# Start-up phase rewritten: modulation by column blocks on the PE, and the first projection of four token tiles accumulated inside that loop

A Trainium2 kernel in Tile, reviewed for correctness before it was run.

## The reference

~~~python
import jax, jax.numpy as jnp
from jax import lax
import numpy as np
D_MODEL = 1024
BATCH = 1
SEQ = 128
DEPTH = 2
DEC_BATCH = 1
DEC_SEQ = 1024
PAST_LEN = 256
GRID_W = 64
HEAD_DIM = 64
FOURIER_GROUPS = 4
FOURIER_GROUP_W = 64
FOURIER_W = FOURIER_GROUPS * FOURIER_GROUP_W
RET_HEADS = 4
RET_DK = 64
RET_DV = 64
RET_QK_W = RET_HEADS * RET_DK
RET_W = RET_HEADS * RET_DV
RET_CHUNK = 128
ATT_Q_HEADS = 8
ATT_KV_HEADS = 2
ATT_GROUP = ATT_Q_HEADS // ATT_KV_HEADS
ATT_W = ATT_Q_HEADS * HEAD_DIM
ATT_KV_W = ATT_KV_HEADS * HEAD_DIM
WINDOW = 128
ATT_BLOCK = 128
N_BRANCH = 3
ROPE_BASE = 10000.0
EPS = 1e-6
SPLITS = (FOURIER_W, FOURIER_W, RET_QK_W, RET_QK_W, RET_W, RET_W,
          ATT_W, ATT_KV_W, ATT_KV_W, ATT_W, N_BRANCH * D_MODEL)
IN_W = sum(SPLITS)
kernel_name = 'hybrid_fourier_retention_swa_diffusion_step'
F32 = jnp.float32
def rms_norm(x, g):
    xf = x.astype(F32)
    y = xf * lax.rsqrt(jnp.mean(xf * xf, axis=-1, keepdims=True) + EPS)
    return (y * g.astype(F32)).astype(x.dtype)
def split_columns(u):
    parts = []
    start = 0
    for w in SPLITS:
        parts.append(u[..., start:start + w])
        start += w
    return parts
def axial_rope(x):
    n = x.shape[1]
    rows = n // GRID_W
    row = jnp.repeat(jnp.arange(rows), GRID_W)
    col = jnp.tile(jnp.arange(GRID_W), rows)
    quarter = HEAD_DIM // 4
    half = HEAD_DIM // 2
    inv = ROPE_BASE ** (-jnp.arange(quarter, dtype=F32) / quarter)
    def rot(xp, pos):
        ang = pos.astype(F32)[:, None] * inv[None, :]
        cos = jnp.cos(ang)[None, :, None, :]
        sin = jnp.sin(ang)[None, :, None, :]
        x1, x2 = xp[..., :quarter], xp[..., quarter:]
        return jnp.concatenate([x1 * cos - x2 * sin, x1 * sin + x2 * cos], axis=-1)
    xf = x.astype(F32)
    return jnp.concatenate([rot(xf[..., :half], row), rot(xf[..., half:], col)], axis=-1).astype(x.dtype)
def fourier_mix(f):
    b, t, _ = f.shape
    fg = f.astype(F32).reshape(b, t, FOURIER_GROUPS, FOURIER_GROUP_W)
    return jnp.fft.fftn(fg, axes=(1, 3), norm='ortho').real.reshape(b, t, FOURIER_W).astype(f.dtype)
def retention_scan(q, k, v, log_gamma, s0):
    b, t, h, _ = q.shape
    dv = v.shape[-1]
    nc = t // RET_CHUNK
    def chunks(a):
        return jnp.moveaxis(a.astype(F32).reshape(b, nc, RET_CHUNK, h, a.shape[-1]), 1, 0)
    i = jnp.arange(RET_CHUNK, dtype=F32)
    diff = i[:, None] - i[None, :]
    intra = jnp.where(diff[None] >= 0,
                      jnp.exp(jnp.maximum(diff, 0.0)[None] * log_gamma[:, None, None]), 0.0)
    read = jnp.exp((i[:, None] + 1.0) * log_gamma[None, :])
    write = jnp.exp((RET_CHUNK - 1.0 - i)[:, None] * log_gamma[None, :])
    carry_decay = jnp.exp(RET_CHUNK * log_gamma)
    def step(s, qkv):
        qc, kc, vc = qkv
        att = jnp.einsum('bihd,bjhd->bhij', qc, kc) * intra
        o = (jnp.einsum('bhij,bjhe->bihe', att, vc)
             + jnp.einsum('bihd,bhde->bihe', qc, s) * read[None, :, :, None])
        s = carry_decay[None, :, None, None] * s + jnp.einsum(
            'bjhd,bjhe->bhde', kc * write[None, :, :, None], vc)
        return s, o
    s_fin, o = lax.scan(step, s0.astype(F32), (chunks(q), chunks(k), chunks(v)))
    return jnp.moveaxis(o, 0, 1).reshape(b, t, h, dv), s_fin
def bidir_retention(q, k, v, ret_logit, s0_f, s0_b):
    lg = jax.nn.log_sigmoid(ret_logit.astype(F32))
    of, sf = retention_scan(q, k, v, lg[0], s0_f)
    ob, sb = retention_scan(q[:, ::-1], k[:, ::-1], v[:, ::-1], lg[1], s0_b)
    return of + ob[:, ::-1], jnp.stack([sf, sb], axis=1)
def softmax_with_sink(logits, sink):
    s = jnp.broadcast_to(sink.astype(F32)[:, :, None, None], logits.shape[:-1] + (1,))
    p = jax.nn.softmax(jnp.concatenate([logits, s], axis=-1), axis=-1)
    return p[..., :-1]
def context_attention(q, k, v, sink):
    b, l = q.shape[:2]
    nb = l // ATT_BLOCK
    scale = HEAD_DIM ** -0.5
    qb = jnp.moveaxis(q.reshape(b, nb, ATT_BLOCK, ATT_KV_HEADS, ATT_GROUP, HEAD_DIM), 1, 0)
    kf = k.astype(F32)
    vf = v.astype(F32)
    def one(qblk):
        logits = jnp.einsum('bqkgd,bskd->bkgqs', qblk.astype(F32), kf) * scale
        p = softmax_with_sink(logits, sink)
        return jnp.einsum('bkgqs,bskd->bqkgd', p, vf)
    o = lax.map(one, qb)
    return jnp.moveaxis(o, 0, 1).reshape(b, l, ATT_W).astype(q.dtype)
def latent_attention(q, k, v, k_ctx, v_ctx, sink):
    b, n = q.shape[:2]
    blk = ATT_BLOCK
    nb = n // blk
    scale = HEAD_DIM ** -0.5
    qb = q.astype(F32).reshape(b, nb, blk, ATT_KV_HEADS, ATT_GROUP, HEAD_DIM)
    pad = ((0, 0), (blk, blk), (0, 0), (0, 0))
    kp = jnp.pad(k.astype(F32), pad)
    vp = jnp.pad(v.astype(F32), pad)
    band = jnp.arange(nb)[:, None] * blk + jnp.arange(3 * blk)[None, :]
    kb = kp[:, band]
    vb = vp[:, band]
    qpos = jnp.arange(nb)[:, None] * blk + jnp.arange(blk)[None, :]
    kpos = band - blk
    valid = ((jnp.abs(qpos[:, :, None] - kpos[:, None, :]) <= WINDOW)
             & (kpos[:, None, :] >= 0) & (kpos[:, None, :] < n))
    loc = jnp.einsum('bnqkgd,bnskd->bnkgqs', qb, kb) * scale
    loc = jnp.where(valid[None, :, None, None], loc, -jnp.inf)
    ctx = jnp.einsum('bnqkgd,blkd->bnkgql', qb, k_ctx.astype(F32)) * scale
    p = softmax_with_sink(jnp.concatenate([loc, ctx], axis=-1), sink)
    o = (jnp.einsum('bnkgqs,bnskd->bnqkgd', p[..., :3 * blk], vb)
         + jnp.einsum('bnkgql,blkd->bnqkgd', p[..., 3 * blk:], v_ctx.astype(F32)))
    return o.reshape(b, n, ATT_W).astype(q.dtype)
def trunk_layer(x, cvec, w_mod, b_mod, g_pre, g_post, w_in, w_four, ret_logit, ret_gn,
                attn_sink, w_pa, w_pb, w_pc, w_out, k_ctx=None, v_ctx=None, s_ctx=None):
    b, t, _ = x.shape
    is_latent = k_ctx is not None
    mod = (jax.nn.silu(cvec) @ w_mod + b_mod).reshape(-1, 1, 3 * D_MODEL)
    shift, scale, gate = jnp.split(mod, 3, axis=-1)
    h = rms_norm(x, g_pre) * (1.0 + scale) + shift
    fx, fz, rq, rk, rv, rz, aq, ak, av, az, mg = split_columns(h @ w_in)
    ya = (fourier_mix(fx) @ w_four) * jax.nn.silu(fz)
    rq = rq.reshape(b, t, RET_HEADS, RET_DK)
    rk = rk.reshape(b, t, RET_HEADS, RET_DK) * (RET_DK ** -0.5)
    rv = rv.reshape(b, t, RET_HEADS, RET_DV)
    aq = aq.reshape(b, t, ATT_Q_HEADS, HEAD_DIM)
    ak = ak.reshape(b, t, ATT_KV_HEADS, HEAD_DIM)
    av = av.reshape(b, t, ATT_KV_HEADS, HEAD_DIM)
    if is_latent:
        rq, rk = axial_rope(rq), axial_rope(rk)
        aq, ak = axial_rope(aq), axial_rope(ak)
        s0f, s0b = s_ctx[:, 0], s_ctx[:, 1]
    else:
        s0f = s0b = jnp.zeros((b, RET_HEADS, RET_DK, RET_DV), F32)
    ro, s_fin = bidir_retention(rq, rk, rv, ret_logit, s0f, s0b)
    ro = rms_norm(ro, ret_gn.reshape(RET_HEADS, RET_DV)).reshape(b, t, RET_W)
    yb = ro.astype(x.dtype) * jax.nn.silu(rz)
    if is_latent:
        ao = latent_attention(aq, ak, av, k_ctx, v_ctx, attn_sink)
    else:
        ao = context_attention(aq, ak, av, attn_sink)
    yc = ao * jax.nn.silu(az)
    ga, gb, gc = jnp.split(jax.nn.sigmoid(mg), N_BRANCH, axis=-1)
    merged = ga * (ya @ w_pa) + gb * (yb @ w_pb) + gc * (yc @ w_pc)
    out = merged @ w_out
    x = x + gate * rms_norm(out, g_post)
    return x, ak, av, s_fin
def setup_inputs(seed: int = 0) -> dict:
    key = jax.random.key(seed)
    ks = jax.random.split(key, 24)
    def nrm(k, shape, s):
        return jax.random.normal(k, shape, F32) * s
    d = D_MODEL
    base_logit = jnp.asarray(np.log(2.0 ** (5 + np.arange(RET_HEADS)) - 1.0), F32)
    return {
        'x_prompt': nrm(ks[0], (BATCH, SEQ, d), 1.0),
        'x_sample': nrm(ks[1], (DEC_BATCH, DEC_SEQ, d), 1.0),
        'cache_k': nrm(ks[2], (DEC_BATCH, DEPTH, PAST_LEN, ATT_KV_HEADS, HEAD_DIM), 1.0),
        'cache_v': nrm(ks[3], (DEC_BATCH, DEPTH, PAST_LEN, ATT_KV_HEADS, HEAD_DIM), 1.0),
        'state_ret': nrm(ks[4], (DEC_BATCH, DEPTH, 2, RET_HEADS, RET_DK, RET_DV), 1.0),
        'c': nrm(ks[5], (DEC_BATCH, d), 1.0),
        'c_ctx': nrm(ks[6], (d,), 1.0),
        'w_mod': nrm(ks[7], (DEPTH, d, 3 * d), 0.5 * d ** -0.5),
        'b_mod': nrm(ks[8], (DEPTH, 3 * d), 0.02),
        'g_pre': 1.0 + nrm(ks[9], (DEPTH, d), 0.02),
        'g_post': 1.0 + nrm(ks[10], (DEPTH, d), 0.02),
        'w_in': nrm(ks[11], (DEPTH, d, IN_W), d ** -0.5),
        'w_four': nrm(ks[12], (DEPTH, FOURIER_W, FOURIER_W), FOURIER_W ** -0.5),
        'ret_decay': base_logit[None, None, :] + nrm(ks[13], (DEPTH, 2, RET_HEADS), 0.1),
        'ret_gn': 1.0 + nrm(ks[14], (DEPTH, RET_W), 0.02),
        'attn_sink': nrm(ks[15], (DEPTH, ATT_KV_HEADS, ATT_GROUP), 0.5),
        'w_branch_a': nrm(ks[16], (DEPTH, FOURIER_W, d), FOURIER_W ** -0.5),
        'w_branch_b': nrm(ks[17], (DEPTH, RET_W, d), RET_W ** -0.5),
        'w_branch_c': nrm(ks[18], (DEPTH, ATT_W, d), ATT_W ** -0.5),
        'w_out': nrm(ks[19], (DEPTH, d, d), d ** -0.5),
    }
def reference(x_prompt, x_sample, cache_k, cache_v, state_ret, c, c_ctx, w_mod, b_mod,
              g_pre, g_post, w_in, w_four, ret_decay, ret_gn, attn_sink,
              w_branch_a, w_branch_b, w_branch_c, w_out):
    xp = x_prompt
    ks_new, vs_new, ss_new = [], [], []
    for l in range(DEPTH):
        xp, k_l, v_l, s_l = trunk_layer(
            xp, c_ctx, w_mod[l], b_mod[l], g_pre[l], g_post[l], w_in[l], w_four[l],
            ret_decay[l], ret_gn[l], attn_sink[l], w_branch_a[l], w_branch_b[l],
            w_branch_c[l], w_out[l])
        ks_new.append(k_l)
        vs_new.append(v_l)
        ss_new.append(s_l)
    new_cache_k = jnp.stack(ks_new, axis=1)
    new_cache_v = jnp.stack(vs_new, axis=1)
    new_state_ret = jnp.stack(ss_new, axis=1)
    xs = x_sample
    for l in range(DEPTH):
        xs = trunk_layer(
            xs, c, w_mod[l], b_mod[l], g_pre[l], g_post[l], w_in[l], w_four[l],
            ret_decay[l], ret_gn[l], attn_sink[l], w_branch_a[l], w_branch_b[l],
            w_branch_c[l], w_out[l],
            k_ctx=cache_k[:, l], v_ctx=cache_v[:, l], s_ctx=state_ret[:, l])[0]
    return (xp, xs, new_cache_k, new_cache_v, new_state_ret)
_drawn_inputs = setup_inputs
def setup_inputs(seed=0):
    import zlib
    import numpy as np
    out = dict(_drawn_inputs(seed))
    spreads = {}
    factors = {'cache_k': 3.228, 'cache_v': 2.685, 'g_post': 6.616, 'ret_gn': 8.0, 'attn_sink': 64.0}
    for name, (base, spread) in spreads.items():
        noise = np.random.default_rng([zlib.crc32(name.encode()), seed]).standard_normal(out[name].shape)
        drawn = base * np.exp(spread * noise) if base else spread * noise
        out[name] = __import__('jax').numpy.asarray(drawn.astype(out[name].dtype))
    for name, factor in factors.items():
        out[name] = (out[name] * factor).astype(out[name].dtype)
    return out
~~~

## The kernel before

This version passed the check below.

Parts that the change does not touch are left out, as marked.

~~~python
from contextlib import ExitStack, nullcontext
import numpy as np
import concourse.bass as bass
import concourse.tile as tile
from concourse import mybir
from concourse._compat import with_exitstack
F32 = mybir.dt.float32
F32R = mybir.dt.float32r
AF = mybir.ActivationFunctionType
ALU = mybir.AluOpType
AX = mybir.AxisListType
PSUM = bass.MemoryType.PSUM
P = 128
D = 1024
KT = 8
NT = 9
TOK = NT * P
CH = 384
NCH = 3
DEPTH = 2
EPS = 1e-6
NEG = -1e30
C_FX, C_FZ, C_RQ, C_RK, C_RV, C_RZ = 0, 256, 512, 768, 1024, 1280
C_AQ, C_AK, C_AV, C_AZ, C_MG = 1536, 2048, 2176, 2304, 2816
G3N = 5
GK = 3
POOLK = (1, 4, 7)
AZP = 400
AZE = 4
AZ_EARLY = range(AZE)
AZ_LATE = range(AZE, 4)
RS2 = float(np.sqrt(0.5))
def shape_constants():
    f32 = np.float32
    c = {}
    c["ident"] = np.eye(P, dtype=f32)
    inv = (f32(10000.0) ** (-np.arange(16, dtype=f32) / f32(16))).astype(f32)
    n = np.arange(1024)
    cos = np.zeros((1024, 2, 2, 16), f32)
    sin = np.zeros((1024, 2, 2, 16), f32)
    for half, pos in enumerate((n // 64, n % 64)):
        ang = (pos.astype(f32)[:, None] * inv[None, :]).astype(f32).astype(np.float64)
        cos[:, half, :, :] = np.cos(ang)[:, None, :]
        sin[:, half, 0, :] = -np.sin(ang)
        sin[:, half, 1, :] = np.sin(ang)
    c["rope"] = np.concatenate([cos.reshape(1024, 64), sin.reshape(1024, 64)], axis=1)
    b = np.arange(P, dtype=np.int64)
    k1 = np.arange(8, dtype=np.int64)
    k2 = np.arange(P, dtype=np.int64)
    idx = (b[:, None, None] * (k1[None, :, None] + 8 * k2[None, None, :])) % 1024
    th = 2.0 * np.pi * idx / 1024.0
    c["dft"] = np.stack([np.cos(th), np.sin(th)], axis=1).reshape(P, 2 * 8 * P).astype(f32)
    i = np.arange(64, dtype=np.int64)
    th = 2.0 * np.pi * ((i[:, None] * i[None, :]) % 64) / 64.0
    cc = np.zeros((P, 2, P), np.float64)
    for g in range(2):
        s = slice(64 * g, 64 * g + 64)
        cc[s, 0, s] = np.cos(th)
        cc[s, 1, s] = -np.sin(th)
    c["cdft"] = cc.reshape(P, 2 * P).astype(f32)
    q = np.arange(P)[:, None]
    s = np.arange(3 * P)[None, :]
# ... lines 63 to 65 left out
    c["rdiff"] = np.concatenate(
        [np.maximum(ii - j, 0), np.maximum(j - ii, 0), np.eye(P) * 0.125], axis=1
    ).astype(f32)
    p = np.arange(P)
    c["rpos"] = np.stack([p + 1, P - p, P - 1 - p, p], axis=1).astype(f32)
    return c
@with_exitstack
def hybrid_step(ctx, tc, ins, cst, outs):
    nc = tc.nc
    PE, ACT, DVE, POOL, SP = nc.tensor, nc.scalar, nc.vector, nc.gpsimd, nc.sync
# ... lines 76 to 80 left out
    def pool(name, bufs=1, side=None, space=None):
        kw = dict(name=nm(name), bufs=bufs, reuse_waits="tile")
        if side is not None:
            kw["side"] = side
        if space is not None:
            kw["space"] = space
        return tc.tile_pool(**kw)
    def dram(name, shape):
        return nc.dram_tensor(name, shape, F32, kind="Internal").ap()
    def mk(pl, shape, tag, dt=F32, **kw):
        return pl.tile(shape, dt, tag=tag, name=nm(tag), **kw)
# ... lines 92 to 102 left out
    def bank(tag, bufs, shape):
        t = ps.tile([P, 512], F32, tag=tag, bufs=bufs, name=nm(tag))
# ... lines 105 to 110 left out
        return v
    def pj(shape):
        return bank("pj", 2, shape)
    def sl(shape):
        return bank("sl", 2, shape)
    def sc(shape):
        return bank("sc", 1, shape)
    def tr(shape):
        return bank("tr", 2, shape)
    def pv(shape):
        return bank("pv", 1, shape)
    ident = mk(const, [P, P], "ident")
    SP.dma_start(ident, cst["ident"])
    mhalf = mk(const, [P, 8], "mhalf")
    POOL.memset(mhalf, -0.5)
    sh = mk(const, [P, KT, 2], "sh")
    sm = mk(const, [P, KT, 2], "sm")
    siluc = mk(const, [P, KT, 2], "siluc")
    shn = mk(const, [P, KT, 2], "shn")
    smn = mk(const, [P, KT, 2], "smn")
    gtn = mk(const, [P, KT, 2], "gtn")
    HH = mk(hp, [P, KT, TOK], "HH", F32R)
    HL = mk(hp, [P, KT, TOK], "HL", F32R)
# ... lines 134 to 136 left out
    wx = [None]
    last_w = [None]
    anchor = {"dve": None, "pe": None}
    def raw_unit():
        return wp.tile([P, 1024], F32, tag="raw", bufs=2, name=nm("raw"))
    def split_unit(raw, pl, tag, bufs):
        hi = pl.tile([P, 1024], F32R, tag=tag + "h", bufs=bufs, name=nm(tag + "h"))
        lo = pl.tile([P, 1024], F32R, tag=tag + "l", bufs=bufs, name=nm(tag + "l"))
        ACT.copy(hi, raw)
        POOL.tensor_tensor(out=lo, in0=raw, in1=f(hi), op=ALU.subtract)
        return hi, lo
    def split_any(raw):
        if wx[0] is None:
            return split_unit(raw, wp, "u", 3)
        unit_n[0] += 1
        if unit_n[0] % 5 in (1, 3, 0):
            return split_unit(raw, wp, "u", 3)
        return split_unit(raw, wx[0], "x", 2)
    def unit_t(w, c0):
        raw = raw_unit()
        last_w[0] = SP.dma_start(
            raw.rearrange("p (k f) -> p k f", k=KT),
            w[:, c0 : c0 + P].rearrange("(k p) f -> p k f", p=P),
        ).ins
        hi, lo = split_any(raw)
        return (
            hi.rearrange("p (k f) -> p k f", k=KT),
            lo.rearrange("p (k f) -> p k f", k=KT),
        )
    def unit_n2(w, k2, cols, split=None):
        raw = raw_unit()
        rv = raw.rearrange("p (k f) -> p k f", k=2)
        o = 0
        for c0, n in cols:
            last_w[0] = SP.dma_start(
                rv[:, :, o : o + n],
                w[k2 * 256 : k2 * 256 + 256, c0 : c0 + n].rearrange("(k p) f -> p k f", p=P),
            ).ins
            o += n
        hi, lo = (split or split_any)(raw)
        return (
            hi.rearrange("p (k f) -> p k f", k=2),
            lo.rearrange("p (k f) -> p k f", k=2),
        )
    def proj_t(u, c, acc):
        hi, lo = u
        tok = slice(c * CH, (c + 1) * CH)
        for k in range(KT):
            PE.matmul(acc, hi[:, k, :], HH[:, k, tok], start=(k == 0), stop=False)
            PE.matmul(acc, hi[:, k, :], HL[:, k, tok], start=False, stop=False)
            i = PE.matmul(acc, lo[:, k, :], HH[:, k, tok], start=False, stop=(k == KT - 1))
        anchor["pe"] = i.ins
    def proj_n(units, t, acc):
        tok = slice(t * P, (t + 1) * P)
        for k in range(KT):
            hi, lo = units[k // 2]
            a, b = HH[:, k, tok], HL[:, k, tok]
            PE.matmul(acc, a, hi[:, k % 2, :], start=(k == 0), stop=False)
            PE.matmul(acc, a, lo[:, k % 2, :], start=False, stop=False)
            i = PE.matmul(acc, b, hi[:, k % 2, :], start=False, stop=(k == KT - 1))
        anchor["pe"] = i.ins
    def gate_evac(pl, acc, out=None):
        th = mk(pl, [P, CH], "gth", bufs=2)
        ACT.activation(th, acc, AF.Tanh, scale=0.5)
        out = th if out is None else out
        anchor["dve"] = DVE.scalar_tensor_tensor(
            out=out, in0=th, scalar=1.0, in1=acc, op0=ALU.add, op1=ALU.mult
        ).ins
        tick()
        return out
    def rstd_of(pl, ss, n, inv_n, eps, tag):
        v = mk(pl, [P, n], tag + "v", bufs=2)
        DVE.tensor_scalar(v, ss, inv_n, eps, op0=ALU.mult, op1=ALU.add)
        r = mk(pl, [P, n], tag + "r", bufs=2)
        POOL.tensor_tensor(out=r, in0=v, in1=mhalf[:, :n], op=ALU.pow)
        return r
    def norm_x(pl, xt):
        xh = mk(pl, [P, D], "xh", bufs=2)
        ss = mk(pl, [P, 1], "ss", bufs=2)
        ACT.activation(xh, xt, AF.Square, accum_out=ss)
        r = rstd_of(pl, ss, 1, 1.0 / D, EPS, "hr")
        DVE.tensor_scalar(xh, xt, r, None, op0=ALU.mult)
        return xh
    def make_h(pl, xt, t, sm, sh):
        s = 0 if t == 0 else 1
        xh = norm_x(pl, xt)
        tok = slice(t * P, (t + 1) * P)
        for half in range(2):
            pt = tr([P, 4, P])
            for kk in range(4):
                k = half * 4 + kk
                PE.transpose(pt[:, kk, :], xh[:, k * P : (k + 1) * P], ident)
            hf = mk(pl, [P, 4, P], "hf")
            for kk in range(4):
                k = half * 4 + kk
                DVE.tensor_scalar(
                    hf[:, kk, :], pt[:, kk, :], sm[:, k, s : s + 1], sh[:, k, s : s + 1],
                    op0=ALU.mult, op1=ALU.add,
                )
            ks = slice(half * 4, half * 4 + 4)
            ACT.copy(HH[:, ks, tok], hf)
            DVE.tensor_tensor(out=HL[:, ks, tok], in0=hf, in1=f(HH[:, ks, tok]), op=ALU.subtract)
    w_mod, b_mod, g_pre, g_post = ins["w_mod"], ins["b_mod"], ins["g_pre"], ins["g_post"]
    def startup(first):
        with pool("st", side="right") as st:
            def load_x(t):
                xt = mk(st, [P, D], "x0", bufs=3)
                SP.dma_start(xt, ins["x_prompt"][0] if t == 0 else ins["x_sample"][0, (t - 1) * P : t * P, :])
                return xt
            xts = [load_x(t) for t in range(3)]
            cT = mk(st, [P, KT, 2], "cT")
            SP.dma_start(cT[:, :, 0], ins["c_ctx"].rearrange("(k p) -> p k", p=P))
            SP.dma_start(cT[:, :, 1], ins["c"][0].rearrange("(k p) -> p k", p=P))
            th = mk(st, [P, KT, 2], "cth")
            ACT.activation(th, cT, AF.Tanh, scale=0.5)
            DVE.tensor_scalar(th, th, 0.5, 0.5, op0=ALU.mult, op1=ALU.add)
            DVE.tensor_tensor(out=siluc, in0=th, in1=cT, op=ALU.mult)
            def chunk(tag, bufs):
                return mk(st, [P, KT, CH], tag, bufs=bufs)
            def prep(t, xt, xT):
                xh = norm_x(st, xt)
                for half in range(2):
                    pt = tr([P, 4, P])
                    for kk in range(4):
                        k = half * 4 + kk
                        PE.transpose(pt[:, kk, :], xh[:, k * P : (k + 1) * P], ident)
                    ACT.copy(xT[:, half * 4 : half * 4 + 4, t % 3 * P : (t % 3 + 1) * P], pt)
            xT = chunk("xT", 1)
            for t in range(3):
                prep(t, xts[t], xT)
            macc = [pj([2, 512]) for _ in range(2)]
            dacc = [mk(st, [P, D], f"dacc{s}") for s in range(2)]
            bm = mk(st, [P, 2, KT], "bm")
            gpr = mk(st, [P, KT], "gpr")
            wms = {}
            def stage(n):
                k, c0 = n % KT, 0 if n >= KT else D
                if n % 3 == 0:
                    wms["big"] = chunk("big", 2).rearrange("p a b -> p (a b)")
                wm = wms["big"][:, n % 3 * D : n % 3 * D + D]
                last_w[0] = SP.dma_start(wm, w_mod[0, k * P : (k + 1) * P, c0 : c0 + D]).ins
                return wm
            for k in range(KT):
                wm = stage(k)
                if k == 2:
                    SP.dma_start(bm, b_mod[0, 0 : 2 * D].rearrange("(s k p) -> p s k", p=P, k=KT))
                    SP.dma_start(gpr, g_pre[0].rearrange("(k p) -> p k", p=P))
                for s in range(2):
                    if k == 0:
                        DVE.tensor_scalar(dacc[s], wm, siluc[:, k, s : s + 1], None, op0=ALU.mult)
                    else:
                        DVE.scalar_tensor_tensor(
                            out=dacc[s], in0=wm, scalar=siluc[:, k, s : s + 1], in1=dacc[s], op0=ALU.mult, op1=ALU.add
                        )
            pr = mk(st, [P, KT, 2], "dred")
            for c in range(0, KT, 2):
                pt = (sc if c % 4 else sl)([P, 2, 2, P])
                for cc in range(2):
                    for s in range(2):
                        PE.transpose(pt[:, cc, s, :], dacc[s][:, (c + cc) * P : (c + cc + 1) * P], ident)
                DVE.tensor_reduce(pr[:, c : c + 2, :], pt, axis=AX.X, op=ALU.add)
            DVE.tensor_tensor(out=sm, in0=pr, in1=bm[:, 1, :].unsqueeze(2).to_broadcast([P, KT, 2]), op=ALU.add)
            DVE.scalar_tensor_tensor(
                out=sm, in0=sm, scalar=1.0, in1=gpr.unsqueeze(2).to_broadcast([P, KT, 2]), op0=ALU.add, op1=ALU.mult
            )
            for k in range(KT):
                for s, tok in ((0, slice(0, P)), (1, slice(P, CH))):
                    DVE.tensor_scalar(xT[:, k, tok], xT[:, k, tok], sm[:, k, s : s + 1], None, op0=ALU.mult)
            for k in range(KT):
                wm = stage(KT + k)
                if k == GK:
                    with tc.issue_after(last_w[0]):
                        next(first)
                for i in range(2):
                    PE.matmul(
                        macc[i], siluc[:, k, :], wm[:, i * 512 : i * 512 + 512], start=(k == 0), stop=(k == KT - 1)
                    )
            last = last_w[0]
            mr = mk(st, [P, D], "xh", bufs=2)
            for i in range(2):
                (DVE.tensor_copy if i else ACT.copy)(mr[:2, i * 512 : i * 512 + 512], macc[i])
                pt = tr([P, 4, 2])
                for c in range(4):
                    PE.transpose(pt[:, c, :], mr[:2, (4 * i + c) * P : (4 * i + c + 1) * P], ident[:2, :2])
                DVE.tensor_tensor(
                    out=sh[:, 4 * i : 4 * i + 4, :], in0=pt,
                    in1=bm[:, 0, 4 * i : 4 * i + 4].unsqueeze(2).to_broadcast([P, 4, 2]), op=ALU.add,
                )
            for s, tok in ((0, slice(0, P)), (1, slice(P, CH))):
                for k in range(KT):
                    b = sh[:, k, s : s + 1]
                    ACT.activation(HH[:, k, tok], xT[:, k, tok], AF.Identity, bias=b)
                    DVE.scalar_tensor_tensor(
                        out=HL[:, k, tok], in0=xT[:, k, tok], scalar=b, in1=f(HH[:, k, tok]),
                        op0=ALU.add, op1=ALU.subtract,
                    )
            def finish(a, b, s, xT):
                tok = slice(a * P, b * P)
                for k in range(KT):
                    hf = xT[:, k, a % 3 * P : (a % 3 + b - a) * P]
                    DVE.tensor_scalar(hf, hf, sm[:, k, s : s + 1], sh[:, k, s : s + 1], op0=ALU.mult, op1=ALU.add)
                    ACT.copy(HH[:, k, tok], hf)
                    eng = POOL if k % 8 in POOLK else DVE
                    eng.tensor_tensor(out=HL[:, k, tok], in0=hf, in1=f(HH[:, k, tok]), op=ALU.subtract)
            xT = chunk("big", 2)
            for t in range(3, 6):
                with tc.issue_after(last):
                    xt = load_x(t)
                prep(t, xt, xT)
            next(first)
            finish(3, 6, 1, xT)
            xT = chunk("big", 2)
            for t in range(6, NT):
                with tc.issue_after(last):
                    xt = load_x(t)
                prep(t, xt, xT)
                next(first)
            finish(6, NT, 1, xT)
        for _ in first:
            pass
    mod_todo, mod_loads = [], []
    MOD_AHEAD = 2
    def mod_load():
        if not mod_todo:
            return
        l, c0, k = mod_todo.pop(0)
        w = mk(const, [P, 256], "mw", bufs=MOD_AHEAD + 1)
        bc = None
        with tc.issue_after(last_w[0]):
            SP.dma_start(w, w_mod[l, k * P : (k + 1) * P, c0 : c0 + 256])
            if k == KT - 1:
                bc = mk(const, [P, 2, 2], "mbc", bufs=2)
                gsrc = g_post if c0 >= 2 * D else g_pre
                SP.dma_start(bc[:, 0, :], b_mod[l, c0 : c0 + 256].rearrange("(k p) -> p k", p=P))
                SP.dma_start(bc[:, 1, :], gsrc[l, c0 % D : c0 % D + 256].rearrange("(k p) -> p k", p=P))
        mod_loads.append((l, c0, k, w, bc))
    def pin(eng):
        return tc.issue_after(anchor[eng]) if anchor[eng] is not None else nullcontext()
    def mod_steps():
        for _ in range(MOD_AHEAD):
            mod_load()
        accs = None
        while mod_loads:
            mod_load()
            l, c0, k, w, bc = mod_loads.pop(0)
            if k == 0:
                accs = [mk(const, [P, 256], f"macc{s}") for s in range(2)]
            for s in range(2):
                with pin("dve"):
                    if k == 0:
                        DVE.tensor_scalar(accs[s], w, siluc[:, k, s : s + 1], None, op0=ALU.mult)
                    else:
                        DVE.scalar_tensor_tensor(
                            out=accs[s], in0=w, scalar=siluc[:, k, s : s + 1], in1=accs[s],
                            op0=ALU.mult, op1=ALU.add,
                        )
            yield
            if k < KT - 1:
                continue
            which = c0 // D
            k0 = (c0 % D) // P
            pt = mod_bank[0]([P, 2, 2, P])
            for s in range(2):
                for c in range(2):
                    with pin("pe"):
                        PE.transpose(pt[:, c, s, :], accs[s][:, c * P : (c + 1) * P], ident)
            pr = mk(const, [P, 2, 2], "mred")
            with pin("dve"):
                DVE.tensor_reduce(pr, pt, axis=AX.X, op=ALU.add)
            dst = (shn, smn, gtn)[which][:, k0 : k0 + 2, :]
            DVE.tensor_tensor(out=dst, in0=pr, in1=bc[:, 0, :].unsqueeze(2).to_broadcast([P, 2, 2]), op=ALU.add)
            if which > 0:
                DVE.scalar_tensor_tensor(
                    out=dst, in0=dst, scalar=1.0 if which == 1 else 0.0,
                    in1=bc[:, 1, :].unsqueeze(2).to_broadcast([P, 2, 2]), op0=ALU.add, op1=ALU.mult,
                )
            if which == 2:
                for s in range(2):
                    SP.dma_start(
                        mod_d[l, s, c0 - 2 * D : c0 - 2 * D + 256].rearrange("(k p) -> p k", p=P), dst[:, :, s]
                    )
            yield
    mod_gen = [iter(())]
    mod_bank = [tr]
    nat_raw = [None]
    def tick(n=1):
        for _ in range(n):
            if next(mod_gen[0], "end") == "end":
                break
    def rope(pl, out, src, nh, t, tag):
        rp = ropet[:, t, :]
        cosb = rp[:, 0:64].unsqueeze(1).to_broadcast([P, nh, 64])
        DVE.tensor_tensor(out=out, in0=src, in1=cosb, op=ALU.mult)
        t2 = mk(pl, [P, nh, 64], tag + "b", bufs=2)
        sv = src.rearrange("p h (a s d) -> p h a s d", a=2, s=2)
        tv = t2.rearrange("p h (a s d) -> p h a s d", a=2, s=2)
        sn = rp[:, 64:128].rearrange("p (a s d) -> p a s d", a=2, s=2)
        for s in range(2):
            DVE.tensor_tensor(
                out=tv[:, :, :, s, :], in0=sv[:, :, :, 1 - s, :],
                in1=sn[:, :, s, :].unsqueeze(1).to_broadcast([P, nh, 2, 16]), op=ALU.mult,
            )
        anchor["dve"] = DVE.tensor_tensor(out=out, in0=out, in1=t2, op=ALU.add).ins
    for l in range(DEPTH):
        last = l == DEPTH - 1
        w_in = ins["w_in"][l]
        gates_d, y_d, n_d, ma_d, r_d = gates_dl[l], y_dl[l], n_dl[l], ma_dl[l], r_dl[l]
        mod_todo += [(l, c0, k) for c0 in range(2 * D, 3 * D, 256) for k in range(KT)]
        if not last:
            mod_todo += [(l + 1, c0, k) for c0 in range(0, 2 * D, 256) for k in range(KT)]
        mod_gen[0] = mod_steps()
        mix = ExitStack()
        wx[0] = mix.enter_context(pool("wx", side="right"))
        mp = mix.enter_context(pool("mix", side="right"))
        ropet = mk(mp, [P, 8, P], "rope")
        if l:
            SP.dma_start(ropet, cst["rope"].rearrange("(t p) f -> p t f", p=P))
        def nat_group(cols, r_heads, c0):
            us = [unit_n2(w_in, k2, cols) for k2 in range(4)]
            if l == 0 and c0 == 0:
                with tc.issue_after(last_w[0]):
                    SP.dma_start(ropet, cst["rope"].rearrange("(t p) f -> p t f", p=P))
            yield
            for t in range(NT):
                acc = pj([P, 8, 64])
                proj_n(us, t, acc.rearrange("p b c -> p (b c)"))
                if l or c0:
                    tick(2)
                ns = mk(mp, [P, 8, 64], "ns", bufs=2)
                kv = mk(mp, [P, 3, 2, 64], "kv", bufs=2) if c0 == 512 else None
                if t == 0:
                    ACT.copy(ns, acc)
                    if kv is not None:
                        SP.dma_start(o_ck[0, l], ns[:, 4:6])
                        SP.dma_start(o_cv[0, l], ns[:, 6:8])
                        ACT.copy(kv[:, 2], acc[:, 6:8])
                else:
                    src = acc[:, 0:r_heads]
                    if nat_raw[0] is not None:
                        src = mk(nat_raw[0], [P, r_heads, 64], "nr", bufs=3)
                        ACT.copy(src, acc[:, 0:r_heads])
                    rope(mp, ns[:, 0:r_heads], src, r_heads, t - 1, "rp")
                    if kv is not None:
                        ACT.copy(kv[:, 2], acc[:, 6:8])
                    elif r_heads < 8:
                        ACT.copy(ns[:, r_heads:8], acc[:, r_heads:8])
                rows = n_d[t * P : (t + 1) * P]
                if kv is None:
                    o0 = 0 if c0 == 0 else 1152
                    SP.dma_start(rows[:, o0 : o0 + 512].rearrange("p (a b) -> p a b", a=8), ns)
                else:
                    for d in range(2):
                        POOL.tensor_copy(kv[:, 0:2, d, :], ns[:, 4:6])
                    SP.dma_start(rows[:, 512:768].rearrange("p (a b) -> p a b", a=4), ns[:, 0:4])
                    SP.dma_start(rows[:, 768:1152].rearrange("p (a b c) -> p a b c", a=3, b=2), kv)
                yield
        g1 = nat_group([(C_RK, 512)], 4, 0)
        if l == 0:
            startup(g1)
        for _ in g1:
            pass
        rc_st = ExitStack()
        rc = rc_st.enter_context(pool("rc"))
        rg = mk(rc, [P, 2], "rgn")
        SP.dma_start(rg, ins["ret_gn"][l].rearrange("(k p) -> p k", p=P))
        DVE.tensor_scalar(rg, rg, 0.5, None, op0=ALU.mult)
        lx = mk(rc, [P, 8], "lx")
        SP.dma_start(lx, ins["ret_decay"][l].rearrange("a b -> (a b)").partition_broadcast(P))
        rpos = mk(rc, [P, 4], "rpos")
        SP.dma_start(rpos, cst["rpos"])
        rdf = mk(rc, [P, 3, P], "rdf")
        SP.dma_start(rdf, cst["rdiff"].rearrange("p (a b) -> p a b", a=3))
        la = mk(rc, [P, 8], "la")
        DVE.scalar_tensor_tensor(out=la, in0=lx, scalar=-1.0, in1=lx, op0=ALU.mult, op1=ALU.max)
        lu = mk(rc, [P, 8], "lu")
        ACT.activation(lu, la, AF.Exp, scale=-1.0)
        ld = mk(rc, [P, 8], "ld")
        DVE.tensor_scalar(ld, lu, 2.0, None, op0=ALU.add)
        DVE.reciprocal(ld, ld)
        ls = mk(rc, [P, 8], "ls")
# ... lines 517 to 527 left out
        RD = mk(rc, [P, 2, 4], "RD")
        WR = mk(rc, [P, 2, 4], "WR")
# ... lines 530 to 535 left out
        CA = mk(rc, [P, 2, 2], "CA")
        lgv = lg.rearrange("p (d k h) -> p d k h", d=2, k=2)
        for hh in range(2):
            pr = slice(64 * hh, 64 * hh + 64)
            ACT.activation(CA[pr], lgv[pr, :, :, hh], AF.Exp, scale=128.0)
        DD = mk(rc, [P, 4, P], "DD")
        for h in range(4):
# ... lines 543 to 548 left out
        DVE.scalar_tensor_tensor(
            out=DD, in0=DD, scalar=0.125, in1=rdf[:, 2, :].unsqueeze(1).to_broadcast([P, 4, P]),
            op0=ALU.mult, op1=ALU.add,
        )
        with pool("fo", side="right") as fo:
            gz = mk(fo, [P, 2, TOK], "gz")
            Pn = mk(fo, [P, NT, 512], "Pn")
            with pool("xt", side="right") as xp:
                MFh = mk(xp, [P, 2, 512], "MFh", F32R)
# ... lines 558 to 560 left out
                w4 = mk(xp, [P, 2, 256], "w4")
                SP.dma_start(w4, ins["w_four"][l].rearrange("(k p) f -> p k f", p=P))
                for i in range(2):
                    mf = sl([P, 2, 256])
                    for r in range(2):
                        PE.matmul(mf[:, r, :], cdft[:, r, :], w4[:, i, :], start=True, stop=True)
                    mfv = MFh[:, i, :].rearrange("p (a b) -> p a b", a=2)
                    ACT.copy(mfv, mf)
                    DVE.tensor_tensor(
                        out=MFl[:, i, :].rearrange("p (a b) -> p a b", a=2), in0=mf, in1=f(mfv), op=ALU.subtract
                    )
                XH = mk(xp, [P, 2, TOK], "XH", F32R)
                XL = mk(xp, [P, 2, TOK], "XL", F32R)
                us = [unit_t(w_in, c0) for c0 in (C_FX, C_FX + P, C_FZ, C_FZ + P)]
                for c in range(NCH):
                    tok = slice(c * CH, (c + 1) * CH)
                    for i in range(4):
                        acc = pj([P, CH])
                        proj_t(us[i], c, acc)
                        if i < 2:
                            ACT.copy(XH[:, i, tok], acc)
                            DVE.tensor_tensor(out=XL[:, i, tok], in0=acc, in1=f(XH[:, i, tok]), op=ALU.subtract)
                        else:
                            gate_evac(fo, acc, gz[:, i - 2, tok])
                for t in range(NT):
                    tok = slice(t * P, (t + 1) * P)
                    acc = sl([P, 512])
                    for i in range(2):
                        PE.matmul(acc, XH[:, i, tok], MFh[:, i, :], start=(i == 0), stop=False)
                        PE.matmul(acc, XH[:, i, tok], MFl[:, i, :], start=False, stop=False)
                        PE.matmul(acc, XL[:, i, tok], MFh[:, i, :], start=False, stop=(i == 1))
                    ACT.copy(Pn[:, t, :], acc)
            with pool("bf", side="right") as bp:
                SD = mk(bp, [P, 8, 2, 256], "SD")
                dft = mk(bp, [P, 2, 8, P], "dft")
                SP.dma_start(dft, cst["dft"].rearrange("p (a b c) -> p a b c", a=2, b=8))
                X = Pn[:, 1:9, :].rearrange("p t (r c) -> p t r c", r=2)
                nat_raw[0] = bp
                g3 = nat_group([(C_RQ, 256), (C_AK, 256)], 6, 512)
                next(g3)
                nb = [0]
                def beside():
                    nb[0] += 1
                    if nb[0] % G3N == 0:
                        next(g3, None)
                def ad(o, a, b):
                    beside()
                    DVE.tensor_tensor(out=o, in0=a, in1=b, op=ALU.add)
                def su(o, a, b):
                    beside()
                    DVE.tensor_tensor(out=o, in0=a, in1=b, op=ALU.subtract)
                def axpy(o, a, s, b):
                    beside()
# ... lines 614 to 643 left out
                for ct in range(2):
                    cs = slice(ct * P, (ct + 1) * P)
                    acc = pv([P, P])
                    for r in range(2):
# ... lines 648 to 655 left out
                    for kh in range(2):
                        acc = pv([P, 4, P])
                        for kk in range(4):
                            k1 = kh * 4 + kk
                            for r in range(2):
                                PE.matmul(
                                    acc[:, kk, :], SD[:, slab[k1], r, cs], dft[:, r, k1, :],
                                    start=(r == 0), stop=(r == 1),
                                )
# ... lines 665 to 673 left out
        with pool("re", side="right") as rp_:
            grz = mk(rp_, [P, 2, TOK], "grz")
            urz = [unit_t(w_in, C_RZ + i * P) for i in range(2)]
            for i in range(2):
                for c in range(NCH):
                    acc = pj([P, CH])
                    proj_t(urz[i], c, acc)
                    gate_evac(rp_, acc, grz[:, i, c * CH : (c + 1) * CH])
            SS = mk(rp_, [P, 8, 2, 2, 64], "SS")
            for d, c in ((0, 0), (1, 7)):
                for hh in range(2):
                    SP.dma_start(
                        SS[64 * hh : 64 * hh + 64, c, :, d, :],
                        ins["state_ret"][0, l, d].rearrange("(k h) d e -> h d k e", h=2)[hh],
                    )
            def kv_sums(ts, banks):
                kvs, vws, out = [], [], []
                for t in ts:
# ... lines 692 to 694 left out
                    for d in range(2):
                        POOL.tensor_tensor(
                            out=vw[:, :, d, :], in0=kv[:, 1], in1=WR[:, d, :].unsqueeze(2).to_broadcast([P, 4, 64]),
                            op=ALU.mult,
                        )
                    kvs.append(kv)
                    vws.append(vw)
                    out.append(banks[len(out)]([P, 2, 2, 64]))
                for kv, vw, kvp in zip(kvs, vws, out):
                    for h in range(4):
# ... lines 705 to 709 left out
            def kv_state(t, kvp):
                if t == 0:
                    st_o = mk(rp_, [P, 2, 2, 64], "sto")
                    ACT.copy(st_o, kvp)
                    for d in range(2):
                        for hh in range(2):
# ... lines 716 to 727 left out
                if c > 0:
                    ACT.copy(SS[:, c - 1, :, 1, :], kvp[:, :, 1, :])
            for n, ts in enumerate(((0,), (1, 2), (3, 4), (5, 6), (7, 8))):
                banks = (sc, pv) if n % 2 else (tr, tr)
                for t, kvp in zip(ts, kv_sums(ts, banks)):
                    kv_state(t, kvp)
# ... lines 734 to 739 left out
            def ret_load(t):
                kvq = mk(rp_, [P, 3, 4, 64], "kvq", bufs=3)
                SP.dma_start(kvq, n_d[t * P : (t + 1) * P, 0:768].rearrange("p (a b c) -> p a b c", a=3, b=4))
                qk = mk(rp_, [P, 2, 2, P], "qk", bufs=2)
                pt = tr([P, 2, 2, P])
                for a, src in ((0, 2), (1, 0)):
                    for k in range(2):
                        PE.transpose(pt[:, a, k, :], kvq[:, src, 2 * k : 2 * k + 2, :].rearrange("p a b -> p (a b)"), ident)
                ACT.copy(qk, pt)
                return kvq, qk
            def ret_a(t, kvq, qk):
                ap_ = [sl([P, 2, P]) for _ in range(2)]
                cp = [b([P, 2, 2, 64]) for b in (sc, pv)] if t else None
                for h in range(4):
                    pr = slice(64 * (h % 2), 64 * (h % 2) + 64)
                    PE.matmul(ap_[h % 2][:, h // 2, :], qk[pr, 1, h // 2, :], qk[pr, 0, h // 2, :], start=True, stop=True)
                if t:
                    for h in range(4):
                        pr = slice(64 * (h % 2), 64 * (h % 2) + 64)
                        PE.matmul(
                            cp[h % 2][:, h // 2].rearrange("p a b -> p (a b)"), qk[pr, 0, h // 2, :],
                            SS[pr, t - 1, h // 2].rearrange("p a b -> p (a b)"), start=True, stop=True,
                        )
                A = mk(rp_, [P, 4, P], "A", bufs=2)
# ... lines 764 to 769 left out
            def ret_b(t, kvq, A, cp):
                op_ = tr([P, 4, 64])
                if t:
                    T = mk(rp_, [P, 4, 2, 64], "T", bufs=2)
# ... lines 774 to 830 left out
        def branch(br, pl, py, s0, M):
# ... lines 832 to 834 left out
            YH, YL = [], []
# ... lines 836 to 887 left out
        with pool("at", side="right") as at:
# ... lines 889 to 921 left out
            def load_q(t, g):
# ... lines 923 to 929 left out
                Q = mk(at, [P, 2, 2, P], "Q", F32R, bufs=2)
# ... lines 931 to 1058 left out
            for t in range(NT):
# ... lines 1060 to 1064 left out
                for g in range(2):
                    Q = load_q(t, g)
# ... lines 1067 to 1079 left out
        M = []
# ... lines 1081 to 1148 left out
_INS = ['x_prompt', 'x_sample', 'cache_k', 'cache_v', 'state_ret', 'c', 'c_ctx', 'w_mod', 'b_mod',
        'g_pre', 'g_post', 'w_in', 'w_four', 'ret_decay', 'ret_gn', 'attn_sink',
        'w_branch_a', 'w_branch_b', 'w_branch_c', 'w_out']
_OUTS = [((1, 128, 1024), 'float32'), ((1, 1024, 1024), 'float32'), ((1, 2, 128, 2, 64), 'float32'),
         ((1, 2, 128, 2, 64), 'float32'), ((1, 2, 2, 4, 64, 64), 'float32')]
def kernel(**inputs):
# ... lines 1155 to 1158 left out
    for name in _INS:
        a = np.ascontiguousarray(inputs[name])
        arrays[f"in_{name}"] = a
        ins[name] = nc.dram_tensor(f"in_{name}", a.shape, mybir.dt.from_np(a.dtype), kind="ExternalInput").ap()
    for name, a in shape_constants().items():
        a = np.ascontiguousarray(a)
        arrays[f"cst_{name}"] = a
        cst[name] = nc.dram_tensor(f"cst_{name}", a.shape, F32, kind="ExternalInput").ap()
    for i, (shape, dtype) in enumerate(_OUTS):
        outs.append(nc.dram_tensor(f"out_{i}", shape, mybir.dt.from_np(np.dtype(dtype)), kind="ExternalOutput").ap())
# ... lines 1169 to 1173 left out
~~~

## The change

The start-up should reach the first projection sooner. Instead of streaming `w_mod` by rows, it loads one 128-column block of shift and one of scale per `k`. It reduces each block on the PE, finishes `h` for that `k` over the first four token tiles, and adds that `k` at once into four open PSUM accumulators. The first group of `nat_group` then evacuates those four accumulators and projects only tiles 4 to 8 itself.

~~~diff
--- before.py
+++ after.py
@@ -22,9 +22,9 @@
 NEG = -1e30
 C_FX, C_FZ, C_RQ, C_RK, C_RV, C_RZ = 0, 256, 512, 768, 1024, 1280
 C_AQ, C_AK, C_AV, C_AZ, C_MG = 1536, 2048, 2176, 2304, 2816
 G3N = 5
-GK = 3
+ET = 4
 POOLK = (1, 4, 7)
 AZP = 400
 AZE = 4
 AZ_EARLY = range(AZE)
@@ -236,123 +236,104 @@
             ks = slice(half * 4, half * 4 + 4)
             ACT.copy(HH[:, ks, tok], hf)
             DVE.tensor_tensor(out=HL[:, ks, tok], in0=hf, in1=f(HH[:, ks, tok]), op=ALU.subtract)
     w_mod, b_mod, g_pre, g_post = ins["w_mod"], ins["b_mod"], ins["g_pre"], ins["g_post"]
-    def startup(first):
+    def startup(first, us, accs, unit):
         with pool("st", side="right") as st:
             def load_x(t):
-                xt = mk(st, [P, D], "x0", bufs=3)
+                xt = mk(st, [P, D], "x0", bufs=4)
                 SP.dma_start(xt, ins["x_prompt"][0] if t == 0 else ins["x_sample"][0, (t - 1) * P : t * P, :])
                 return xt
-            xts = [load_x(t) for t in range(3)]
             cT = mk(st, [P, KT, 2], "cT")
+            bm = mk(st, [P, 2, KT], "bm")
+            gpr = mk(st, [P, KT], "gpr")
+            def load_wm(k):
+                w = []
+                for j in range(2):
+                    wm = mk(st, [P, KT, P], "wm", bufs=5)
+                    c0 = j * D + k * P
+                    last_w[0] = SP.dma_start(wm, w_mod[0, :, c0 : c0 + P].rearrange("(k p) f -> p k f", p=P)).ins
+                    w.append(wm)
+                return w
+            xts = [load_x(t) for t in range(ET)]
             SP.dma_start(cT[:, :, 0], ins["c_ctx"].rearrange("(k p) -> p k", p=P))
             SP.dma_start(cT[:, :, 1], ins["c"][0].rearrange("(k p) -> p k", p=P))
+            SP.dma_start(bm, b_mod[0, 0 : 2 * D].rearrange("(s k p) -> p s k", p=P, k=KT))
+            SP.dma_start(gpr, g_pre[0].rearrange("(k p) -> p k", p=P))
+            wms = [load_wm(0)]
+            us.append(unit(0))
+            wms.append(load_wm(1))
             th = mk(st, [P, KT, 2], "cth")
             ACT.activation(th, cT, AF.Tanh, scale=0.5)
             DVE.tensor_scalar(th, th, 0.5, 0.5, op0=ALU.mult, op1=ALU.add)
             DVE.tensor_tensor(out=siluc, in0=th, in1=cT, op=ALU.mult)
-            def chunk(tag, bufs):
-                return mk(st, [P, KT, CH], tag, bufs=bufs)
-            def prep(t, xt, xT):
-                xh = norm_x(st, xt)
+            DVE.tensor_scalar(bm[:, 1, :], bm[:, 1, :], 1.0, None, op0=ALU.add)
+            def prep(n, xt, xT):
+                ss = mk(st, [P, 1], "ss", bufs=2)
+                ACT.activation(mk(st, [P, D], "x2"), xt, AF.Square, accum_out=ss)
+                r = rstd_of(st, ss, 1, 1.0 / D, EPS, "hr")
+                DVE.tensor_scalar(xt, xt, r, None, op0=ALU.mult)
                 for half in range(2):
                     pt = tr([P, 4, P])
                     for kk in range(4):
                         k = half * 4 + kk
-                        PE.transpose(pt[:, kk, :], xh[:, k * P : (k + 1) * P], ident)
-                    ACT.copy(xT[:, half * 4 : half * 4 + 4, t % 3 * P : (t % 3 + 1) * P], pt)
-            xT = chunk("xT", 1)
-            for t in range(3):
+                        PE.transpose(pt[:, kk, :], xt[:, k * P : (k + 1) * P], ident)
+                    out = xT[:, half * 4 : half * 4 + 4, n * P : (n + 1) * P]
+                    (DVE.tensor_copy if half else ACT.copy)(out, pt)
+            xT = mk(st, [P, KT, ET * P], "xT")
+            for t in range(ET):
                 prep(t, xts[t], xT)
-            macc = [pj([2, 512]) for _ in range(2)]
-            dacc = [mk(st, [P, D], f"dacc{s}") for s in range(2)]
-            bm = mk(st, [P, 2, KT], "bm")
-            gpr = mk(st, [P, KT], "gpr")
-            wms = {}
-            def stage(n):
-                k, c0 = n % KT, 0 if n >= KT else D
-                if n % 3 == 0:
-                    wms["big"] = chunk("big", 2).rearrange("p a b -> p (a b)")
-                wm = wms["big"][:, n % 3 * D : n % 3 * D + D]
-                last_w[0] = SP.dma_start(wm, w_mod[0, k * P : (k + 1) * P, c0 : c0 + D]).ins
-                return wm
+            for t, b in enumerate((pj, pj, sl, sl)):
+                accs[t] = b([P, 512])
+            ends = []
             for k in range(KT):
-                wm = stage(k)
-                if k == 2:
-                    SP.dma_start(bm, b_mod[0, 0 : 2 * D].rearrange("(s k p) -> p s k", p=P, k=KT))
-                    SP.dma_start(gpr, g_pre[0].rearrange("(k p) -> p k", p=P))
-                for s in range(2):
-                    if k == 0:
-                        DVE.tensor_scalar(dacc[s], wm, siluc[:, k, s : s + 1], None, op0=ALU.mult)
-                    else:
-                        DVE.scalar_tensor_tensor(
-                            out=dacc[s], in0=wm, scalar=siluc[:, k, s : s + 1], in1=dacc[s], op0=ALU.mult, op1=ALU.add
-                        )
-            pr = mk(st, [P, KT, 2], "dred")
-            for c in range(0, KT, 2):
-                pt = (sc if c % 4 else sl)([P, 2, 2, P])
-                for cc in range(2):
-                    for s in range(2):
-                        PE.transpose(pt[:, cc, s, :], dacc[s][:, (c + cc) * P : (c + cc + 1) * P], ident)
-                DVE.tensor_reduce(pr[:, c : c + 2, :], pt, axis=AX.X, op=ALU.add)
-            DVE.tensor_tensor(out=sm, in0=pr, in1=bm[:, 1, :].unsqueeze(2).to_broadcast([P, KT, 2]), op=ALU.add)
-            DVE.scalar_tensor_tensor(
-                out=sm, in0=sm, scalar=1.0, in1=gpr.unsqueeze(2).to_broadcast([P, KT, 2]), op0=ALU.add, op1=ALU.mult
-            )
-            for k in range(KT):
-                for s, tok in ((0, slice(0, P)), (1, slice(P, CH))):
-                    DVE.tensor_scalar(xT[:, k, tok], xT[:, k, tok], sm[:, k, s : s + 1], None, op0=ALU.mult)
-            for k in range(KT):
-                wm = stage(KT + k)
-                if k == GK:
-                    with tc.issue_after(last_w[0]):
-                        next(first)
-                for i in range(2):
-                    PE.matmul(
-                        macc[i], siluc[:, k, :], wm[:, i * 512 : i * 512 + 512], start=(k == 0), stop=(k == KT - 1)
+                if k + 2 < KT:
+                    if k % 2 == 0:
+                        us.append(unit(k // 2 + 1))
+                    wms.append(load_wm(k + 2))
+                pm = tr([P, 2, 2])
+                for j in range(2):
+                    for kk in range(KT):
+                        with tc.issue_after(ends[k - 2]) if k > 1 else nullcontext():
+                            PE.matmul(
+                                pm[:, j, :], wms[k][j][:, kk, :], siluc[:, kk, :], start=(kk == 0), stop=(kk == KT - 1)
+                            )
+                DVE.tensor_scalar(sh[:, k, :], pm[:, 0, :], bm[:, 0, k : k + 1], None, op0=ALU.add)
+                DVE.tensor_scalar(
+                    sm[:, k, :], pm[:, 1, :], bm[:, 1, k : k + 1], gpr[:, k : k + 1], op0=ALU.add, op1=ALU.mult
+                )
+                for s, tok in ((0, slice(0, P)), (1, slice(P, ET * P))):
+                    DVE.tensor_scalar(
+                        xT[:, k, tok], xT[:, k, tok], sm[:, k, s : s + 1], sh[:, k, s : s + 1], op0=ALU.mult, op1=ALU.add
                     )
+                tok = slice(0, ET * P)
+                ACT.copy(HH[:, k, tok], xT[:, k, :])
+                POOL.tensor_tensor(out=HL[:, k, tok], in0=xT[:, k, :], in1=f(HH[:, k, tok]), op=ALU.subtract)
+                hi, lo = us[k // 2]
+                for t in range(ET):
+                    tk = slice(t * P, (t + 1) * P)
+                    a, b = HH[:, k, tok][:, tk], HL[:, k, tok][:, tk]
+                    PE.matmul(accs[t], a, hi[:, k % 2, :], start=(k == 0), stop=False)
+                    PE.matmul(accs[t], a, lo[:, k % 2, :], start=False, stop=False)
+                    i = PE.matmul(accs[t], b, hi[:, k % 2, :], start=False, stop=(k == KT - 1))
+                ends.append(i.ins)
             last = last_w[0]
-            mr = mk(st, [P, D], "xh", bufs=2)
-            for i in range(2):
-                (DVE.tensor_copy if i else ACT.copy)(mr[:2, i * 512 : i * 512 + 512], macc[i])
-                pt = tr([P, 4, 2])
-                for c in range(4):
-                    PE.transpose(pt[:, c, :], mr[:2, (4 * i + c) * P : (4 * i + c + 1) * P], ident[:2, :2])
-                DVE.tensor_tensor(
-                    out=sh[:, 4 * i : 4 * i + 4, :], in0=pt,
-                    in1=bm[:, 0, 4 * i : 4 * i + 4].unsqueeze(2).to_broadcast([P, 4, 2]), op=ALU.add,
-                )
-            for s, tok in ((0, slice(0, P)), (1, slice(P, CH))):
-                for k in range(KT):
-                    b = sh[:, k, s : s + 1]
-                    ACT.activation(HH[:, k, tok], xT[:, k, tok], AF.Identity, bias=b)
-                    DVE.scalar_tensor_tensor(
-                        out=HL[:, k, tok], in0=xT[:, k, tok], scalar=b, in1=f(HH[:, k, tok]),
-                        op0=ALU.add, op1=ALU.subtract,
-                    )
             def finish(a, b, s, xT):
                 tok = slice(a * P, b * P)
                 for k in range(KT):
-                    hf = xT[:, k, a % 3 * P : (a % 3 + b - a) * P]
+                    hf = xT[:, k, : (b - a) * P]
                     DVE.tensor_scalar(hf, hf, sm[:, k, s : s + 1], sh[:, k, s : s + 1], op0=ALU.mult, op1=ALU.add)
                     ACT.copy(HH[:, k, tok], hf)
                     eng = POOL if k % 8 in POOLK else DVE
                     eng.tensor_tensor(out=HL[:, k, tok], in0=hf, in1=f(HH[:, k, tok]), op=ALU.subtract)
-            xT = chunk("big", 2)
-            for t in range(3, 6):
-                with tc.issue_after(last):
-                    xt = load_x(t)
-                prep(t, xt, xT)
             next(first)
-            finish(3, 6, 1, xT)
-            xT = chunk("big", 2)
-            for t in range(6, NT):
-                with tc.issue_after(last):
-                    xt = load_x(t)
-                prep(t, xt, xT)
-                next(first)
-            finish(6, NT, 1, xT)
+            with tc.issue_after(last):
+                xts = [load_x(t) for t in range(ET, NT)]
+            for a, b in ((4, 6), (6, 8), (8, NT)):
+                xT = mk(st, [P, KT, 2 * P], "xT2")
+                for t in range(a, b):
+                    prep(t - a, xts[t - ET], xT)
+                finish(a, b, 1, xT)
         for _ in first:
             pass
     mod_todo, mod_loads = [], []
     MOD_AHEAD = 2
@@ -450,17 +431,21 @@
         mp = mix.enter_context(pool("mix", side="right"))
         ropet = mk(mp, [P, 8, P], "rope")
         if l:
             SP.dma_start(ropet, cst["rope"].rearrange("(t p) f -> p t f", p=P))
-        def nat_group(cols, r_heads, c0):
-            us = [unit_n2(w_in, k2, cols) for k2 in range(4)]
+        def nat_group(cols, r_heads, c0, us=None, accs={}):
+            if us is None:
+                us = [unit_n2(w_in, k2, cols) for k2 in range(4)]
             if l == 0 and c0 == 0:
                 with tc.issue_after(last_w[0]):
                     SP.dma_start(ropet, cst["rope"].rearrange("(t p) f -> p t f", p=P))
             yield
             for t in range(NT):
-                acc = pj([P, 8, 64])
-                proj_n(us, t, acc.rearrange("p b c -> p (b c)"))
+                if t in accs:
+                    acc = accs[t].rearrange("p (b c) -> p b c", b=8)
+                else:
+                    acc = pj([P, 8, 64])
+                    proj_n(us, t, acc.rearrange("p b c -> p (b c)"))
                 if l or c0:
                     tick(2)
                 ns = mk(mp, [P, 8, 64], "ns", bufs=2)
                 kv = mk(mp, [P, 3, 2, 64], "kv", bufs=2) if c0 == 512 else None
@@ -489,11 +474,14 @@
                         POOL.tensor_copy(kv[:, 0:2, d, :], ns[:, 4:6])
                     SP.dma_start(rows[:, 512:768].rearrange("p (a b) -> p a b", a=4), ns[:, 0:4])
                     SP.dma_start(rows[:, 768:1152].rearrange("p (a b c) -> p a b c", a=3, b=2), kv)
                 yield
-        g1 = nat_group([(C_RK, 512)], 4, 0)
         if l == 0:
-            startup(g1)
+            us1, accs1 = [], {}
+            g1 = nat_group([(C_RK, 512)], 4, 0, us1, accs1)
+            startup(g1, us1, accs1, lambda k2: unit_n2(w_in, k2, [(C_RK, 512)]))
+        else:
+            g1 = nat_group([(C_RK, 512)], 4, 0)
         for _ in g1:
             pass
         rc_st = ExitStack()
         rc = rc_st.enter_context(pool("rc"))
~~~

## The check

The check is the build for the chip, then a run in the instruction-level simulator with its race detector on. The run must end, and the outputs must be finite and agree with the reference within bounds. The ways it can end:

A. it passes
B. a data race: two accesses to the same memory (SBUF, PSUM or DRAM) that nothing orders, a PSUM bank conflict among them
C. a semaphore race: a wait that different increments can meet, or an increment or clear that is not ordered with a wait and can change what the wait sees
D. deadlock or hang: instructions wait on each other for ever, whether the build finds the cycle, the simulator stops, or the run times out
E. NaN or inf turns up in an output or on the way
F. wrong values: finite, but they differ from the reference by more than the check allows
G. a read of memory that was never written or still holds another tile's data, or an access out of bounds
H. the build refuses the kernel: no space, an operand or instruction that the hardware rules do not allow, or a check of the builder such as low-precision accumulation
I. the chip stops the program with an error

## The review, before the run

**Modulation algebra.** `load_wm` reads `w_mod[0, :, c0 : c0 + P]` as `p k f`. The matmul of `wms[k][j][:, kk, :]` with `siluc[:, kk, :]` therefore gives `[f, s]` summed over all 1024 rows. `j=0` is shift and `j=1` is scale. `bm[:, 1, :]` is raised by 1.0 first, so `sm = (pm + b + 1) * g_pre` and `sh = pm + b`, as the reference has it. Columns 0..127 take `s=0` and 128..511 take `s=1`, which matches one prompt tile and three sample tiles.

**PSUM groups.** `pm` holds two groups in one bank, and the second `start` clears the bits of the whole bank. The `j=0` group is complete by then, and clearing bits leaves the data. Same-bank accesses of two engines within a tile are serialised, so DVE cannot read `pm[:, 0, :]` while the PE writes `pm[:, 1, :]`. `mf[:, r, :]` already places two started groups in one bank.

**Long accumulators.** `accs` takes two `pj` and two `sl` banks, each with its own bank. `start` is set only at `k == 0`, and 24 matmuls run per bank. No other `pj` or `sl` tile is first written before `nat_group` reads these. `startup` otherwise uses only `tr`. Tile 4 takes `pj` after `accs[0]` is evacuated, and the Fourier `mf` takes `sl` after `accs[2]`. All eight banks remain accounted for: 2+2+1+2+1.

**Unit indices.** `unit(0)` precedes the loop, and units 1, 2, 3 come at k = 0, 2, 4, so `us[k // 2]` always exists. The split counter sends the four units to u, x, u, x, inside 3 and 2 slots. `raw` has two slots, freed by the split alone. The generator body starts only at `next(first)`, when `us` is full.

**Slots of `wm`.** There are 16 tiles over 5 slots. Tile 5 (k=2, j=1) waits for the matmuls of k=0, j=0, which need only earlier loads. Tile 9 waits for tile 4, whose matmuls are pinned behind `ends[0]`. That needs `us[0]`, `HH` and `HL` of k=0. Tile 13 waits for tile 8, pinned behind `ends[2]`, which needs `us[1]`, loaded at k=0. No load waits on something that needs a later load, even with SP in strict code order.

**Slots of `x0`.** Five late loads share 4 slots, and the list is built before any `prep`. This is the place that deserves the least trust. The load of tile 8 waits for `prep(4)`, which needs tile 4 and a `tr` bank but no later load, so no cycle forms. The `tr` order is eight `prep` tiles, eight `pm`, then later `prep` tiles; DVE or ACT frees each.

**`xT2`.** One slot is used three times. Each refill waits for `finish` of the previous pair. The last use writes and reads only 128 columns, so nothing unwritten is read.

**In-place work.** `prep` scales `xt` in place after `Square` has read it, and `r` depends on `ss`. The PE transposes follow. The `x2` output is never read. DVE rewrites `xT[:, k, tok]`, then ACT and POOL read it; all are tracked tiles.

**Space.** The old `st` held 12+8+12+24+8 = 64 KiB per partition in its large tags. The new one holds 16 (`x0`) + 4 (`x2`) + 20 (`wm`) + 16 (`xT`) + 8 (`xT2`) = 64 KiB, and drops `dred`.

**Operands.** The `pm` matmuls are F32 on both sides, and the `accs` matmuls are F32R on both. POOL touches only SBUF; each DVE instruction has at most one PSUM tensor input.

**Numerics.** The hi/lo split keeps the same three products. Only summation order changes, and shift already came from an fp32 matmul.

**Tokens.** `finish` covers 4–6, 6–8 and 8–9, so with 0–3 every `HH` and `HL` column is written. The default `accs={}` is never mutated by `nat_group`.

Chances: A 89%, B 2%, C 1%, D 3%, E 0.5%, F 2%, G 1%, H 1%, I 0.5%.

Forecast: A.

## The result

The version passed the check. It also gave the right result on a Trainium2 chip.

## Why

Two runs decide the outcome: this version passed the check, and it gave the right result on a Trainium2 chip. No run with a part left out is shown, so each slip named below is not run.

**Four accumulators open across the loop.** `for t, b in enumerate((pj, pj, sl, sl))` takes both `pj` banks and both `sl` banks. `start=(k == 0)` clears each bank once, and nothing else in `startup` writes a `pj` or `sl` bank before `nat_group` evacuates these four. `nat_group` evacuates tiles 0 to 3 in code order before tile 4 asks for a `pj` bank.

A third `pj` in place of the last `sl` would have closed a cycle. In code order the waiter is the first matmul into that third tile, in the trip k = 0. The holder's release is the evacuation of `accs[0]`, after the loop. The matmul would wait for that evacuation, and the evacuation needs the k = 7 matmuls. From k = 2 on, the `pm` matmuls of the loop are pinned behind `ends[k - 2]`, the last matmul into that third tile two trips before, so the loop could not finish.

**Two sums in one `pm` bank.** The loop runs `j` outside and `kk` inside, so the shift sum is complete when the scale sum starts. The Trainium skill, "PSUM — Partial Sum Buffer", says that a starting matmul clears the written-bits of the whole bank, on the partition quadrants it writes, but not its data. With the loops exchanged, the scale's start would clear the shift's bits after one term. On a chip the shift's next matmul would then overwrite that term, giving finite wrong values.

**`wm` slots.** Sixteen tiles share five slots, so tile n waits for tile n − 5.
- In trip k, from k = 1 on, tile 2k + 4 waits for the second tile of block k − 1, read in the trip before; tile 4 takes the free fifth slot.
- Tile 2k + 5 waits for the first tile of block k. Here the waiter, the load, stands before the holder's readers, the `pm` matmuls of the same trip.
- Those matmuls need `wms[k]`, `siluc`, a `tr` bank and `ends[k - 2]`. All of these rest on loads issued earlier, because `us[k // 2]` is appended before the loop or at least two trips before it is read.

**`x0` slots.** Tiles 4 to 7 take the slots freed by the first four `prep` calls. The load of tile 8 stands in code before `prep` of tile 4 and waits for that call's transposes. That call needs tile 4, a `tr` bank, the `xT2` slot and scratch slots such as `x2` and `ss`, and nothing behind the waiting load.

**`xT2` columns.** `prep(t - a, ...)` writes from column 0 and `hf = xT[:, k, : (b - a) * P]` reads exactly what was written, including the lone last tile. The old offset `a % 3 * P` would give 128 for a = 4 and run past a 256-column tile.

**Values.** `bm[:, 1, :]` is raised by 1.0 once before the loop. The scale is therefore `(pm + b + 1) * gpr`, as in the reference. Without that line the scale would lose one whole `gpr`. The hi/lo projection keeps its three products.

**Not settled.** The runs do not show how close the numbers lie to the bounds. They do not show whether `issue_after(ends[k - 2])` is needed for anything but order on the PE. Nor do they show whether fewer `wm` slots would also pass.

## On a chip

The Trainium skill's PSUM page says that the chip does not arbitrate two engines in one bank and quadrant: it raises an error, and data can be wrong. How closely the simulator matches the chip's fp32 and F32R matmul rounding rests on nothing shown. For this version the run on the chip came out right.

## The review in hindsight

The forecast was right. The deciding steps were the slot counts for `wm` and the bank count for `accs`: the review followed `wm` tiles 5, 9 and 13 and the tiles that take `pj` and `sl` after `accs` to what frees their slots, and found no path to a later load. It did not name `wm` tiles 7, 11 and 15, which follow the same pattern.

Three steps were looser than they read.
- "the list is built before any `prep`" is not exact. Four `prep` calls already stand before it, and they free the slots for tiles 4 to 7; only tile 8 waits on a later `prep`. The conclusion stands.
- "The split counter sends the four units to u, x, u, x" assumes where the counter starts, on a line left out. The assumption was not needed: any four consecutive counts modulo 5 give at most three `u` and two `x`, which fit the 3 and 2 slots.
- "shift already came from an fp32 matmul" covers only half of the numeric change. The scale moved from a DVE accumulation with a PE transpose and a DVE reduction to the PE, and for that half the review said no more than that only summation order changes.

## What to carry to other kernels

When a change keeps accumulators open across a loop, count the banks of each tag and, where the accumulators take all of them, check that no other tile of that tag is first written before the accumulators are read. When two sums share one PSUM bank, check that the first is complete before the second starts, since a start clears the written-bits of the whole bank on the partition quadrants it writes. When loads run ahead of their readers, write down which older tile each load waits for, and check that the readers of that tile need no load issued behind it.
